# A change to a kernel

A Trainium2 kernel in Tile. Each change is traced through the code before it is run; then its result is given, and at the end why.

## The inputs

From the reference program:

~~~python
D_MODEL = 1024
BATCH = 1
SEQ = 256
DEPTH = 2
CTX_LEN = 256
GRID_W = 64
HEAD_DIM = 64
ATTN_WIDTH = D_MODEL // 2
SGU_WIDTH = D_MODEL // 4
FOURIER_WIDTH = D_MODEL // 4
MIX_WIDTH = ATTN_WIDTH + SGU_WIDTH + FOURIER_WIDTH
N_Q_HEADS = ATTN_WIDTH // HEAD_DIM
N_KV_HEADS = N_Q_HEADS // 4
KV_WIDTH = N_KV_HEADS * HEAD_DIM
SGU_HEAD_DIM = 64
N_SGU_HEADS = SGU_WIDTH // SGU_HEAD_DIM
FOURIER_GROUP_DIM = 64
N_FOURIER_GROUPS = FOURIER_WIDTH // FOURIER_GROUP_DIM
IN_WIDTH = ATTN_WIDTH + 2 * KV_WIDTH + 2 * SGU_WIDTH + FOURIER_WIDTH
Q_END = ATTN_WIDTH
K_END = Q_END + KV_WIDTH
V_END = K_END + KV_WIDTH
U_END = V_END + SGU_WIDTH
G_END = U_END + SGU_WIDTH
WINDOW = 128
BLOCK = 128
CHUNK = 128
D_FF = 4 * D_MODEL
ROPE_THETA = 10000.0
EPS = 1e-6
NEG_INF = -1e30
DEPTH_2 = 1
PLE_DIM = 256
LRU_WIDTH = D_MODEL
LRU_BLOCKS = 8
LRU_BLOCK = LRU_WIDTH // LRU_BLOCKS
CONV_WIDTH = 4
LRU_C = 8.0
LRU_A_MIN = 0.9
LRU_A_MAX = 0.999
GLA_HEADS = 4
GLA_RANK = 16
GLA_TAU = 16.0
def setup_inputs(seed=0):
    out = dict(first_inputs(seed))
    for name, value in second_inputs(seed + 1).items():
        if name != "x":
            out[name + "_2"] = value
    return out
def setup_inputs(seed=0):
    import zlib
    import numpy as np
    out = dict(_drawn_inputs(seed))
    spreads = {}
    factors = {'sink': 8.0,
     'b_sgu': 7.235,
     'g_sgu': 36.945,
     'ln2_g_2': 8.696,
     'ln2_b_2': 8.138,
     'w_ple_gate_2': 23.648,
     'b_ple_gate_2': 200.0,
     'p_2': 5.972,
     'w_ple_2': 5.931}
    for name, (base, spread) in spreads.items():
        noise = np.random.default_rng([zlib.crc32(name.encode()), seed]).standard_normal(out[name].shape)
        drawn = base * np.exp(spread * noise) if base else spread * noise
        out[name] = __import__('jax').numpy.asarray(drawn.astype(out[name].dtype))
    for name, factor in factors.items():
        out[name] = (out[name] * factor).astype(out[name].dtype)
    return out
~~~

## The kernel

This version passes the check below. Parts that the changes do not touch are left out, as marked.

~~~python
import math
from contextlib import ExitStack
import numpy as np
import concourse.bass as bass
import concourse.tile as tile
from concourse import mybir
from concourse._compat import with_exitstack
F32 = mybir.dt.float32
F32R = mybir.dt.float32r
BF16 = mybir.dt.bfloat16
U8 = mybir.dt.uint8
U32 = mybir.dt.uint32
I32 = mybir.dt.int32
AF = mybir.ActivationFunctionType
ALU = mybir.AluOpType
AX = mybir.AxisListType
PSUM = bass.MemoryType.PSUM
P = 128
D = 1024
S = 256
T = 512
KC = 8
NE = 32
CAP = 64
EPS = 1e-6
EPS5 = 1e-5
ALPHA = 2.0 ** 0.25
XS = (256, 512, 1)
CS = (0, 256, 0)
# ... lines 30 to 36 stand in the diff
for _name, _n in (
    ("g_pre_mix", 16), ("g_post_mix", 16), ("g_pre_ff", 16), ("g_post_ff", 16), ("g_mix", 16),
    ("b_ada", 96), ("conv_w", 32), ("conv_b", 8), ("lru_b_r", 8), ("lru_b_i", 8), ("lam", 8),
    ("gla_b", 4), ("gla_g", 2), ("ln1_g", 8), ("ln1_b", 8), ("ln2_g", 8), ("ln2_b", 8), ("g_sgu", 4),
):
    PRM[_name] = (_off, _n)
    _off += _n
NPRM = _off
def constants():
    f = np.float32
    out = {}
    out["ident"] = np.eye(P, dtype=f)
    rot = np.zeros((64, 64))
    for i in range(16):
        rot[i, 16 + i] = -1
        rot[16 + i, i] = 1
# ... lines 53 to 57 left out
    out["rotT"] = r2.astype(f)
    a = 2 * np.pi * ((np.arange(S)[:, None] * np.arange(S)[None, :]) % S) / S
    cs = np.concatenate([np.cos(a), np.sin(a)], 1) / 128.0
    dft_s = cs.reshape(2, P, 512).transpose(1, 0, 2).reshape(P, 1024)
    b = 2 * np.pi * ((np.arange(64)[:, None] * np.arange(64)[None, :]) % 64) / 64
# ... lines 63 to 66 left out
    out["dft"] = np.concatenate([dft_s, bd.transpose(1, 0, 2).reshape(P, 256)], 1).astype(f)
    row = np.repeat(np.arange(4), 64).astype(f)
    col = np.tile(np.arange(64), 4).astype(f)
    inv = f(10000.0) ** (-np.arange(16, dtype=f) / f(16))
    ar, ac = row[:, None] * inv[None], col[:, None] * inv[None]
    ang = np.concatenate([ar, ar, ac, ac], 1).astype(f)
    cosT = np.cos(ang).T
    sinT = np.sin(ang).T
    out["rope"] = np.ascontiguousarray(
        np.stack([np.concatenate([cosT, cosT]), np.concatenate([sinT, sinT])], 1)).astype(f)
    i = np.arange(P)[:, None]
    j = np.arange(P)[None, :]
    m = np.zeros((P, 896))
    m[:, 256:384] = np.where(j >= i, 0.0, -8e30)
    m[:, 768:896] = np.where(j <= i, 0.0, -8e30)
    out["amask"] = m.astype(f)
    gm = np.zeros((P, len(LEVELS), P), f)
    jj = np.arange(P)[:, None]
    ii = np.arange(P)[None, :]
    for n, L in enumerate(LEVELS):
        gm[:, n] = ((jj // (2 * L) == ii // (2 * L)) & (jj % (2 * L) < L) & (ii % (2 * L) >= L))
    out["gmask"] = gm
    sm = np.ones((P, 2, S))
    sm[:, 0, ::64] = 0
    sm[:, 1, ::128] = 0
    out["smask"] = sm.astype(f)
    out["lstrict"] = (np.arange(P)[:, None] < np.arange(P)[None, :]).astype(f)
    out["iota"] = np.concatenate([np.tile(np.arange(S), (P, 1)), np.arange(P)[:, None]], 1).astype(f)
    return out
def cols(v):
    v = np.asarray(v)
    return v.reshape(-1, P).T
def kmajor(w, n):
    k, m = w.shape
    return np.ascontiguousarray(w.reshape(k // P, P, m // n, n).transpose(2, 1, 0, 3))
def layout(i):
    A = {}
    ctx, x = i["ctx"][0], i["x"][0]
    A["xt"] = np.ascontiguousarray(np.concatenate([ctx, x]).reshape(T, KC, P).transpose(2, 1, 0))
    A["xtok"] = np.ascontiguousarray(np.concatenate([ctx, x]).reshape(4, P, D).transpose(1, 0, 2))
    gb = np.zeros((2, 2, P, 2, 512), np.float32)
    for l in range(2):
        for n, (sec, name) in enumerate(((2, "g_post_mix"), (5, "g_post_ff"))):
            for j in range(2):
                c = slice(512 * j, 512 * j + 512)
                at = 32 * j + 64 * n
                gb[l, n, at:at + 2, 0] = i["b_ada"][l][sec * D:sec * D + D][c]
# ... lines 114 to 120 left out
    def put(name, blocks):
        o, n = PRM[name]
        prm[:, o:o + n] = np.concatenate(blocks, 1)
    perm = np.concatenate([np.concatenate([np.arange(64) + 64 * g, np.arange(64) + 64 * (4 + g)]) for g in range(4)])
    mixp = np.concatenate([perm, np.arange(512, 1024)])
# ... lines 126 to 140 left out
    inp = np.concatenate([np.arange(512, 640), np.arange(640, 768), perm, np.arange(768, 1536)])
# ... lines 142 to 150 left out
    w2 = i["w_in_2"][0]
    sp = np.cumsum([0, 1024, 1024, 512, 512, 1024, 1024, 16, 1024, 1024])
    seg = [w2[:, sp[n]:sp[n + 1]] for n in range(9)]
    A["w_in2"] = np.concatenate([kmajor(seg[n], 256) for n in (2, 3, 0, 4, 1, 7, 8, 5)])
# ... lines 155 to 159 left out
    A["rows"] = np.stack([i[n][0] for n in ("ln1_g_2", "ln1_b_2", "ln2_g_2", "ln2_b_2", "b_ple_gate_2")]).reshape(40, P)
# ... lines 161 to 173 left out
class Emit:
    def __init__(self, tc, A, out, cap=CAP):
        self.tc, self.nc, self.A, self.out, self.cap = tc, tc.nc, A, out, cap
# ... lines 177 to 179 left out
    def run(self):
        with ExitStack() as top:
            tc = self.tc
            self.turn = 0
            self.w1 = self.ring(top, "w1", 4, "right")
            self.rings = [self.w1] * 4
            self.cst = top.enter_context(tc.tile_pool(name="cst", bufs=1, side="left"))
            with ExitStack() as sx:
                self.xp = sx.enter_context(tc.tile_pool(name="xp", bufs=1, side="left"))
                self.load_consts()
                with ExitStack() as s1:
                    self.tm = s1.enter_context(tc.tile_pool(name="tm1", bufs=2, side="left"))
                    self.c1 = s1.enter_context(tc.tile_pool(name="c1", bufs=1, side="left"))
                    self.yp = s1.enter_context(tc.tile_pool(name="yp", bufs=2, side="left"))
                    self.wh = s1.enter_context(tc.tile_pool(name="wh1", bufs=3, side="left"))
                    self.hp = s1.enter_context(tc.tile_pool(name="hp", bufs=2, side="left"))
                    self.block1(s1)
                self.keep = top.enter_context(tc.tile_pool(name="keep", bufs=1, side="right"))
                self.h1 = self.keep.tile([P, 2, D], F32, name="h1")
                self.bu = [self.keep.tile([P, 512], F32R, name="bu" + e) for e in ("hi", "lo")]
                self.oh0 = self.keep.tile([P, 2, 64], F32, name="oh0")
                s2, s5 = ExitStack(), ExitStack()
                self.late = s2.enter_context(tc.tile_pool(name="late", bufs=1, side="right"))
                self.tm = s2.enter_context(tc.tile_pool(name="tm2", bufs=2, side="right"))
                self.pg = top.enter_context(tc.tile_pool(name="pg", bufs=2, space=PSUM))
                self.ps = s2.enter_context(tc.tile_pool(name="ps2", bufs=3, space=PSUM))
                self.wh = s5.enter_context(tc.tile_pool(name="wh2", bufs=3, side="right"))
                with ExitStack() as s3:
                    self.b2 = s3.enter_context(tc.tile_pool(name="b2", bufs=1, side="left"))
                    self.block2()
            self.w2 = self.ring(top, "w2", 9, "left")
            yp = s5.enter_context(tc.tile_pool(name="y2", bufs=1, side="right"))
            self.y2 = [yp.tile([P, KC, S], F32R, name="y" + e) for e in ("hi", "lo")]
            self.todo = self.ahead()
            self.block2_gates()
            self.block2_out()
            s5.close()
            self.w3 = self.ring(top, "w3", 5, "left")
# ... lines 218 to 225 stand in the diff
        pool = st.enter_context(self.tc.tile_pool(name=name, bufs=n, side=side))
        return pool
    def const(self, name, shape, dt=F32, pool=None, q=None):
        t = (pool or self.cst).tile(shape, dt, name="c_" + name)
        (q or self.nc.scalar).dma_start(t, self.A[name])
        return t
    def load_consts(self):
        nc, A, cst = self.nc, self.A, self.cst
        self.xT = self.xp.tile([P, KC, T], F32, tag="x", name="xT")
        self.cc = self.const("cc", [P, KC, 2], q=nc.sync)
        self.ident = self.const("ident", [P, P], q=nc.sync)
        self.prm = self.const("prm", [P, NPRM], q=nc.sync)
        self.ones = cst.tile([P, P], F32, name="ones")
        nc.vector.memset(self.ones, 1.0)
        self.nhalf = cst.tile([P, 1], F32, name="nhalf")
        nc.vector.memset(self.nhalf, -0.5)
        self.rk = cst.tile([P, 2, NE], F32, name="rk")
        self.G = cst.tile([P, 2, NE], F32, name="G")
        self.GT = cst.tile([NE, S], F32, name="GT")
        self.sp = cst.tile([P, 8], F32, name="sp")
# ... lines 246 to 249 left out
        self.perm = cst.tile([P, NE], F32, name="perm")
        self.pi = cst.tile([1, NE], I32, name="pi")
    def block1(self, s1):
        nc, A = self.nc, self.A
        tc = self.tc
        for l, streams in enumerate(((XS, CS), (XS,))):
            with ExitStack() as sm:
                ma = sm.enter_context(tc.tile_pool(name="ma%d" % l, bufs=1, side="left"))
# ... lines 258 to 269 left out
                mx = sm.enter_context(tc.tile_pool(name="mx%d" % l, bufs=1, side="left"))
# ... lines 271 to 273 left out
            with tc.tile_pool(name="pso%d" % l, bufs=2, space=PSUM) as po, ExitStack() as sl:
                if l == 0:
                    self.ut = s1.enter_context(tc.tile_pool(name="ut", bufs=2, side="left"))
                self.lt = sl.enter_context(tc.tile_pool(name="lt%d" % l, bufs=1, side="left"))
# ... lines 278 to 281 left out
    def begin(self):
        nc, A, tc = self.nc, self.A, self.tc
        with ExitStack() as s0:
            ws = s0.enter_context(tc.tile_pool(name="ws", bufs=3, side="left"))
# ... lines 286 to 315 left out
            def fin(k):
                e, pf = ev[:, k % 2 * S:k % 2 * S + S], self.aux()
                for b in range(2):
                    self.mm(pf[:, 2 * b:2 * b + 2], e[:, b * P:b * P + P], self.sel)
# ... lines 320 to 335 left out
            with tc.manual_schedule():
# ... lines 337 to 346 left out
                self.rotT = self.const("rotT", [P, P], pool=self.c1, q=nc.sync)
                self.rope = self.const("rope", [P, 2, S], pool=self.c1, q=nc.sync)
# ... lines 349 to 372 left out
                for m in range(4):
# ... lines 374 to 377 left out
                    elif m == 1:
# ... lines 379 to 423 left out
    def slot(self, pool=None):
        if pool is None:
            pool = self.rings[self.turn % len(self.rings)]
            self.turn += 1
# ... lines 428 to 439 left out
    def halves(self, raw, cut, pools=None):
        k, n = raw.shape[1:]
        out = []
        for j in range(2):
            r = raw[:, j * k // 2:(j + 1) * k // 2, :] if cut == 0 else raw[:, :, j * n // 2:(j + 1) * n // 2]
            shape = [P] + list(r.shape[1:])
            pool = pools[j] if pools else self.wh
# ... lines 447 to 539 left out
    def rows(self, l, n, streams):
# ... lines 541 to 547 left out
        for st in streams:
            r = out[st[2]] = self.lt.tile([P, D], F32, tag="grow", name="grow", bufs=2)
            for j in range(2):
# ... lines 551 to 554 left out
                nc.scalar.activation(r[:, 512 * j:512 * j + 512], p, AF.Copy, scale=float(D) ** 0.5)
# ... lines 556 to 576 left out
    def scaled(self, t, u, z):
# ... lines 578 to 585 left out
        nc.vector.tensor_scalar(u[:, a], x[:, a], z[:, 3:4], float(D) ** 0.5, op0=ALU.mult, op1=ALU.mult)
        nc.vector.tensor_scalar(z[:, 2:3], z[:, 3:4], float(D) ** 0.5, None, op0=ALU.mult)
# ... lines 588 to 608 left out
    def ada_setup(self):
# ... lines 610 to 619 left out
        self.sel = cst.tile([P, 2], F32, name="sel")
        nc.vector.tensor_reduce(self.sel, self.ident.rearrange("p (j c) -> p c j", j=4)[:, 0:2, :], axis=AX.X, op=ALU.add)
# ... lines 622 to 696 left out
    def tick(self, n=1):
        for _ in range(n):
            next(self.todo, None)
# ... lines 700 to 705 left out
    def mixers(self, l, mx, h, m, order):
        nc, A = self.nc, self.A
# ... lines 708 to 716 left out
        tick = self.tick
# ... lines 718 to 727 left out
        def q():
            for c in range(2):
                w = self.weight(A["w_in"][l, 1 + c], 1)
                tick(2)
# ... lines 732 to 783 left out
        for n in range(1, 9):
            run["t%d" % n] = lambda n=n: tick(n)
# ... lines 786 to 801 left out
    def outs(self, l, streams):
        with ExitStack() as so:
            own = so.enter_context(self.tc.tile_pool(name="wo%d" % l, bufs=5, side="left"))
            w, run = {}, iter(())
            G = self.rows(l, 0, streams)
# ... lines 807 to 927 left out
    def ff(self, l, streams):
        tc, nc, A, h = self.tc, self.nc, self.A, self.h
# ... lines 930 to 932 left out
        with tc.tile_pool(name="ffp%d" % l, bufs=2, side="left") as fp:
# ... lines 934 to 961 left out
            def down(g):
                a = at[g]
                for c in range(2):
                    w = self.weight(A["w_ff2"][l, g, c], 0)
                    if both:
                        self.tick(2 if c == 0 or g == NG - 2 else 1)
# ... lines 968 to 976 left out
            def last():
# ... lines 978 to 987 left out
                if both:
                    self.tick(9)
                run = iter(())
# ... lines 991 to 1019 left out
            for g in range(NG - 1):
                if g > 0 or not both:
                    up(g + 1, lo, hi)
                if g == NG - 3:
                    G = self.rows(l, 1, streams)
# ... lines 1025 to 1027 left out
    def block2(self):
        tc, nc, A, bp = self.tc, self.nc, self.A, self.b2
        self.early = [self.load(A["w_in2"][c]) for c in range(3)]
        q = nc.sync
        wg = self.const("w_glr", [P, KC, 16], pool=bp, q=q)
        gw = bp.tile([16, 512], F32, tag="E", name="gw")
        q.dma_start(gw, A["gla_w"])
        sm = self.const("smask", [P, 2, S], pool=bp, q=q)
        def b4(name, bufs=1):
# ... lines 1037 to 1071 left out
        nc.scalar.activation(t1, t1, AF.Exp, scale=-1.0)
        nc.scalar.activation(t1, t1, AF.Ln, bias=1.0)
        nc.vector.scalar_tensor_tensor(zb, zb, 0.0, t1, op0=ALU.min, op1=ALU.subtract)
        for hd in range(4):
            nc.vector.tensor_tensor_scan(b64[:, hd, :], sm[:, 0, :], zb[:, hd, :], 0.0, op0=ALU.mult, op1=ALU.add)
            nc.vector.tensor_tensor_scan(b128[:, hd, :], sm[:, 1, :], zb[:, hd, :], 0.0, op0=ALU.mult, op1=ALU.add)
        lw = bp.tile([P, 2, 8, P], F32, tag="b8", name="lw", bufs=2)
        nc.sync.dma_start(lw, A["lru_w"])
        cw, cb = self.pr("conv_w"), self.pr("conv_b")
        def conv(m, p):
            xp = bp.tile([P, S + 4], F32, tag="xp", name="xp", bufs=2)
            nc.gpsimd.memset(xp[:, 0:4], 0.0)
            nc.scalar.activation(xp[:, 4:], p, AF.Copy)
            o = xc[:, m, :]
            nc.vector.tensor_scalar(o, xp[:, 1:1 + S], cw[:, m:m + 1], cb[:, m:m + 1], op0=ALU.mult, op1=ALU.add)
            for j in range(1, 4):
                nc.vector.scalar_tensor_tensor(o, xp[:, 1 + j:1 + j + S], cw[:, 8 * j + m:8 * j + m + 1], o,
                                               op0=ALU.mult, op1=ALU.add)
        proj(conv, 4)
        self.io = self.const("iota", [P, S + 1], pool=self.keep, q=nc.sync)
        gf = bp.tile([P, len(LEVELS), P], F32, tag="K", name="gf", bufs=4)
        nc.sync.dma_start(gf, A["gmask"])
        gm = bp.tile([P, len(LEVELS), P], U8, name="gm")
        nc.scalar.activation(gm, gf, AF.Copy)
        self.lru(b4, lw, xc, ya)
        scores = self.gla(b4, q_, k_, b64, b128, gm)
        v = bp.tile([P, 2, D], F32, tag="b8", name="v", bufs=2)
        for c in range(4):
            w = self.weight(A["w_in2"][self.n2], 0)
            self.n2 += 1
            for t in range(2):
                p = self.bank()[:, :256]
                self.gemm_r(p, w, h, t * P)
                nc.scalar.activation(v[:, t, 256 * c:256 * c + 256], p, AF.Copy)
        graw = self.xp.tile([P, KC, S], F32, tag="x", name="graw")
        proj(lambda m, p: nc.scalar.activation(graw[:, m, :], p, AF.Copy), 4)
        self.gla_out(b4, scores, v)
        for m in (0, 4):
            g = graw[:, m:m + 4, :]
            nc.scalar.activation(g, g, AF.Gelu_apprx_tanh)
            nc.vector.tensor_mul(ya[:, m:m + 4, :], ya[:, m:m + 4, :], g)
        self.split(self.const("b_up", [P, 512], pool=self.late, q=nc.sync), *self.bu)
# ... lines 1114 to 1130 left out
    def block2_gates(self):
# ... lines 1132 to 1138 left out
        def step(evac):
            for c in range(4):
                self.proj(lambda m, p: evac(2 * c + m, p), 1)
                self.tick()
        self.tick(4)
        step(times(ya, AF.Sigmoid))
        step(times(o, AF.Sigmoid))
        yh, yl = self.y2
        def silu(m, p):
            t = self.tm.tile([P, S], F32, tag="nt", name="sg")
            nc.scalar.activation(t, p, AF.Sigmoid)
            u = self.tm.tile([P, S], F32, tag="nf", name="su")
            nc.vector.tensor_mul(u, p, t)
            nc.gpsimd.tensor_mul(u, o[:, m, :], u)
            nc.vector.tensor_add(u, ya[:, m, :], u)
            self.split(u, yh[:, m, :], yl[:, m, :])
        step(silu)
        t = self.tm.tile([1, 4], F32, tag="r", name="ex", bufs=6)
# ... lines 1157 to 1163 stand in the diff
        for e in range(2):
            for k in range(KC):
                self.W[e][0].append(self.up_chunk(NE - 1 - e, k, next(pools)()))
                yield
            for c in range(4):
                self.W[e][1].append(self.dn_chunk(NE - 1 - e, c, next(pools)()))
                yield
    def hsplit(self, name):
        return tuple(self.late.tile([P, KC, S], F32R, tag="H", name=name + e, bufs=2) for e in ("hi", "lo"))
    def block2_out(self):
        nc, A = self.nc, self.A
        yh, yl = self.y2
        xt = self.h1
        for nh in range(2):
            pt = [self.bank(), self.bank()]
            for kh in range(2):
                w = self.weight(A["w_out2"][kh, nh], 0)
                if nh == 1 and kh == 1:
                    self.tick(4)
# ... lines 1183 to 1193 left out
    def block2_end(self):
        nc, lp, xt = self.nc, self.late, self.h1
        hT = lp.tile([P, KC, S], F32, tag="H", name="h1T", bufs=2)
        route = self.router(lp, hT)
# ... lines 1198 to 1200 left out
        for t in range(2):
            self.norm_tok(xt[:, t, :], xt[:, t, :])
            for c in range(2):
# ... lines 1204 to 1206 left out
                for b in range(4):
                    k = 4 * c + b
                    o, i = hT[:, k, t * P:t * P + P], p[:, b * P:b * P + P]
# ... lines 1210 to 1299 left out
    def lru(self, b4, lw, xc, ya):
        nc, sp = self.nc, self.sp
        br, bi = self.pr("lru_b_r"), self.pr("lru_b_i")
        rs, us = [], []
        for half in range(2):
# ... lines 1305 to 1307 left out
            for m in range(4):
# ... lines 1309 to 1314 left out
                nc.vector.tensor_scalar(r[:, m, :], r[:, m, :], sp[:, g:g + 1], None, op0=ALU.mult)
# ... lines 1316 to 1331 left out
    def decay(self):
# ... lines 1333 to 1335 left out
        e, w, w2, s, mn = (z[:, 8 * i:8 * i + 8] for i in range(5))
# ... lines 1337 to 1341 left out
        nc.vector.tensor_mul(w2, w, w)
        nc.vector.tensor_scalar(s, w2, 1.0 / 19, 1.0 / 17, op0=ALU.mult, op1=ALU.add)
        for m in (15, 13, 11, 9, 7, 5, 3, 1):
            nc.vector.tensor_mul(s, s, w2)
# ... lines 1346 to 1348 left out
        nc.vector.scalar_tensor_tensor(self.sp, s, 16.0, mn, op0=ALU.mult, op1=ALU.subtract)
    def router(self, bp, hT):
        nc, A = self.nc, self.A
        wr = self.const("w_router", [P, KC, NE], pool=bp)
        ls = self.const("lstrict", [P, P], pool=bp)
        io = bp.tile([P, NE], F32, name="iorev")
        nc.vector.tensor_scalar(io, self.io[:, 0:NE], -1.0, float(NE - 1), op0=ALU.mult, op1=ALU.add)
# ... lines 1356 to 1361 left out
        m8 = self.m8 = self.keep.tile([P, 2, 8], F32, name="m8")
        oh = self.oh = self.keep.tile([P, 2, 4, NE], F32, name="ohr")
        yield
        for t in range(2):
            pl = self.aux()[:, 0:NE]
            for k in range(KC):
                self.mm(pl, hT[:, k, t * P:t * P + P], wr[:, k, :], k == 0, k == KC - 1)
# ... lines 1369 to 1372 left out
            nc.vector.tensor_tensor(oh[:, t], io[:, None, :].to_broadcast([P, 4, NE]),
                                    xf[:, t, 0:4, None].to_broadcast([P, 4, NE]), op=ALU.is_equal)
            nc.vector.tensor_reduce(M[:, t, :], oh[:, t].rearrange("p k e -> p e k"), axis=AX.X, op=ALU.add)
# ... lines 1376 to 1380 left out
        rk = self.rk
        nc.vector.scalar_tensor_tensor(rk.rearrange("p t e -> p (t e)"), pr[:, 0:2 * NE], 1.0,
                                       M.rearrange("p t e -> p (t e)"), op0=ALU.add, op1=ALU.mult)
        nc.vector.tensor_scalar(rk, rk, -1.0, None, op0=ALU.add)
        for t in range(2):
            nc.vector.tensor_scalar(self.oh0[:, t, :], self.io[:, 0:64], rk[:, t, 0:1], None, op0=ALU.is_equal)
# ... lines 1387 to 1391 left out
    def gates(self, mp, pt):
        nc, m8, oh, G = self.nc, self.m8, self.oh, self.G
        g4 = mp.tile([P, 2, 8], F32, tag="g4", name="g4", bufs=1)
        nc.vector.tensor_scalar(g4[:, :, 4:5], m8[:, :, 0:1], -1.0, None, op0=ALU.mult)
        for t in range(2):
# ... lines 1397 to 1399 left out
            nc.vector.tensor_mul(oh[:, t], oh[:, t], g4[:, t, 0:4, None].to_broadcast([P, 4, NE]))
            nc.vector.tensor_reduce(G[:, t, :], oh[:, t].rearrange("p k e -> p e k"), axis=AX.X, op=ALU.add)
# ... lines 1402 to 1404 left out
    def order(self, mp):
        nc, rk, G, num, perm, io = self.nc, self.rk, self.G, self.num, self.perm, self.io
        z = mp.tile([P, 512], F32, tag="gc", name="oz", bufs=1)
        u = mp.tile([P, 512], F32, tag="uc", name="ou", bufs=1).bitcast(U32)
# ... lines 1409 to 1413 left out
        nc.vector.tensor_scalar(at, io[:, 0:NE], 2.0, c8[:, 0:1], op0=ALU.subtract, op1=ALU.is_equal)
        am = u[:, 32:64]
        nc.vector.tensor_copy(am, at)
        nc.vector.tensor_scalar(perm, io[:, 0:NE], -1.0, float(NE - 1), op0=ALU.mult, op1=ALU.add)
        nc.vector.tensor_copy(z[:, 402:403], perm[:, BIG:BIG + 1])
        nc.vector.copy_predicated(perm, am, z[:, 402:403].to_broadcast([P, NE]))
        nc.vector.tensor_scalar(perm[:, BIG:BIG + 1], c8[:, 0:1], -1.0, float(NE - 3), op0=ALU.mult, op1=ALU.add)
        nc.vector.tensor_copy(self.pi, perm[0:1, :])
        nc.vector.tensor_copy(both[:, 0:2, :], rk)
# ... lines 1423 to 1430 left out
        nc.vector.tensor_copy(rk[:, :, 1:], both[:, 0:2, 1:])
        nc.vector.tensor_copy(G[:, :, 1:], both[:, 2:4, 1:])
        cum, cnt = self.cum, both[:, 4, :]
        nc.vector.tensor_scalar(n, cnt, float(self.cap), None, op0=ALU.is_gt)
        for b in range(2, -(-S // self.cap)):
            nc.vector.scalar_tensor_tensor(n, cnt, float(self.cap * b), n, op0=ALU.is_gt, op1=ALU.add)
# ... lines 1437 to 1442 left out
    def dn_chunk(self, e, c, pool=None):
        return self.load(self.A["w_down"][e][2 * c * P:2 * c * P + 2 * P, :].rearrange("(i p) d -> p i d", p=P), pool)
    def start(self, sel, pool=None):
        a = (pool or self.tm).tile([P, 4, 64], F32R, tag="sel", name="sel", bufs=1)
        self.nc.gpsimd.tensor_copy(a, sel.to_broadcast([P, 4, 64]))
        pu = [self.gbank() for g in range(2)]
        for g in range(2):
            for i, b in enumerate(self.bu):
                self.mm(pu[g], a[:, 2 * g:2 * g + 2, :].rearrange("p h s -> p (h s)"), b, i == 0, False)
        return pu
    def moe(self, st):
        tc, nc, A, C = self.tc, self.nc, self.A, self.cap
        mp = st.enter_context(tc.tile_pool(name="moe", bufs=2, side="right"))
        mc = st.enter_context(tc.tile_pool(name="moec", bufs=1, side="right"))
        pa = st.enter_context(tc.tile_pool(name="pacc", bufs=1, space=PSUM))
        ps = st.enter_context(tc.tile_pool(name="pmoe", bufs=2, space=PSUM))
# ... lines 1459 to 1465 stand in the diff
        W = {e: (up.__getitem__, dn.__getitem__) for e, (up, dn) in self.W.items()}
        acc = [[pa.tile([P, 512], F32, name="acc%d%d" % (t, hh)) for hh in range(2)] for t in range(2)]
        g1, b1 = self.pr("ln1_g"), self.pr("ln1_b")
        rows = self.const("rows", [40, P], pool=mc)
        def row(i, h):
            p = aux()
            for k in range(4):
                j = 8 * i + 4 * h + k
                self.mm(p[:, k * P:k * P + P], self.ident[:40, j:j + 1].to_broadcast([40, P]), rows)
# ... lines 1475 to 1486 stand in the diff
                for j in range(2):
                    for t in range(2):
                        self.mm(p[:, j * w:j * w + w], self.h1[:, t, (k + j) * P:(k + j) * P + P], oh[:, t, :],
                                t == 0, t == 1)
                a, b = slice(k, k + 1), slice(k + 1, k + 2)
                nc.scalar.activation(xg[:, k, :], p[:, 0:w], AF.Identity, scale=g1[:, a], bias=b1[:, a])
                nc.vector.tensor_scalar(xg[:, k + 1, :], p[:, w:2 * w], g1[:, b], b1[:, b], op0=ALU.mult, op1=ALU.add)
                yield
        def gathered(rk, n):
            out = []
            for _ in gather(rk, n, out):
                pass
            return out[0]
        pend = []
        def scatter():
            while pend:
                gT, y, first, last = pend.pop(0)
                for t in range(2):
                    for h in range(2):
                        self.mm(acc[t][h], gT[64 * h:64 * h + 64, t * P:t * P + P], y[64 * h:64 * h + 64, :], first, last)
        def block(sets, W, pu, nxt, first=False, last=False, out=None, mid=None):
            up, dn = W
            gTs, aTs = [], []
            for (rk, G, xg, o), sel in zip(sets, nxt):
                for k in range(KC):
                    wk = up(k)
                    for g in range(2):
                        for h in range(2):
                            self.mm(pu[g][64 * h:64 * h + C, :], xg[:, k, o:o + C],
                                    wk[:, g * D + h * 512:g * D + h * 512 + 512], False, k == KC - 1)
                self.pinned = out is None
                scatter()
                gc = mp.tile([P, 512], F32, tag="gc", name="gc", bufs=1)
                sg = mp.tile([P, 512], F32, tag="sg", name="sg", bufs=1)
                uc = mp.tile([P, 512], F32, tag="uc", name="uc", bufs=1)
                nc.vector.tensor_scalar(gc, pu[0], 7.0, None, op0=ALU.min)
                nc.vector.tensor_scalar(uc, pu[1], 7.0, -7.0, op0=ALU.min, op1=ALU.max)
                nc.scalar.activation(sg, gc, AF.Sigmoid, scale=1.702)
                nc.vector.scalar_tensor_tensor(uc, uc, 1.0, gc, op0=ALU.add, op1=ALU.mult)
                nc.vector.tensor_mul(uc, uc, sg)
                if sel is not None:
                    pu = self.start(sel)
                go = mp.tile([P, 2, 2, 64], F32, tag="go", name="go", bufs=1)
                pg = aux()
                for t in range(2):
# ... lines 1532 to 1538 stand in the diff
                    mid(0)
                p = aux()
                for c in range(4):
                    self.tr(p[:, c * P:c * P + P], uc[:, c * P:c * P + P])
                if mid:
                    mid(1)
                self.pinned = False
                aT = mp.tile([P, 4, 2, 64], F32, tag=("aT", "gc")[len(aTs)], name="aT", bufs=1)
                nc.scalar.activation(aT.rearrange("p c h s -> p (c h s)"), p, AF.Copy)
                aTs.append(aT)
            pds = [aux() for _ in sets]
            for k in range(KC):
                wk = dn(k // 2) if k % 2 == 0 else wk
                for aT, pd in zip(aTs, pds):
                    for h in range(2):
                        self.mm(pd[64 * h:64 * h + 64, :], aT[:, k % 4, k // 4, :],
                                wk[:, (k % 2) * D + 512 * h:(k % 2) * D + 512 * h + 512], k == 0, k == KC - 1)
            for i, (gT, pd) in enumerate(zip(gTs, pds)):
                y = mp.tile([P, 512], F32, tag=("aT", "sg")[i], name="y", bufs=1)
                nc.vector.tensor_copy(y, pd)
                if out is None:
                    pend.append((gT, y, first, last))
                    continue
                for t in range(2):
                    for h in range(2):
                        po = self.gbank()
                        self.mm(po, gT[64 * h:64 * h + 64, t * P:t * P + P], y[64 * h:64 * h + 64, :])
                        d = out[:, t, 512 * h:512 * h + 512]
                        nc.vector.tensor_add(d, d, po)
            return pu
        wg = {}
        def gates(h):
            for k in range(2):
                wg[k, h] = self.load(A["w_gate"][k, h], w1, True)
        def ahead(e):
            ev = nc.values_load(self.pi[0:1, e:e + 1], engines=[mybir.EngineType.SP], min_val=0, max_val=NE - 1)
            if e == NE - 1:
                n = len(self.rings)
                self.rings = [self.rings[(self.turn + i) % n] for i in range(n)]
# ... lines 1578 to 1584 stand in the diff
            if e == NE - 1:
                gates(0)
            W[e] = up.__getitem__, dn.__getitem__
        def rest(num_items):
            num = mc.tile([P, 4], F32, name="num")
            ctr, ei, exi, off = (num[:, i:i + 1] for i in range(4))
            w, b = mc.tile([P, NE], F32, name="wsel"), mc.tile([P, NE], F32, name="bsel")
            rg = mc.tile([P, 2, 2], F32, name="rg")
            sel = mc.tile([P, 4, 1], F32, name="sel")
            idx = mc.tile([1, 1], I32, name="idx")
            nc.vector.memset(ctr, 0.0)
            exm = mc.tile([P, NE], F32, name="exm")
            nc.vector.tensor_copy(exm, self.ex)
            nc.vector.tensor_scalar(exm[:, BIG:BIG + 1], exm[:, BIG:BIG + 1], -1.0, None, op0=ALU.add)
            def pick(out, src):
                nc.vector.tensor_mul(b, src, w)
                nc.vector.tensor_reduce(out, b, axis=AX.X, op=ALU.add)
            def item():
                nc.vector.tensor_scalar(b, self.ex, ctr, None, op0=ALU.is_gt)
                nc.vector.scalar_tensor_tensor(w, self.cum, ctr, b, op0=ALU.is_gt, op1=ALU.subtract)
                pick(ei, self.perm)
                nc.vector.tensor_copy(idx, ei[0:1, :])
                pick(exi, exm)
                nc.vector.tensor_sub(off, ctr, exi)
                nc.vector.tensor_scalar(off, off, 1.0, float(C), op0=ALU.add, op1=ALU.mult)
                for t in range(2):
                    pick(rg[:, 0, t:t + 1], self.rk[:, t, :])
                    pick(rg[:, 1, t:t + 1], self.G[:, t, :])
                nc.vector.tensor_scalar(rg[:, 0, :], rg[:, 0, :], off, None, op0=ALU.subtract)
                for q in range(4):
                    nc.vector.tensor_scalar(sel[:, q, :], ei, float(NE * q), io[:, S:S + 1], op0=ALU.add,
                                            op1=ALU.is_equal)
            item()
            with tc.For_i(0, num_items, 1):
                ev = nc.values_load(idx[0:1, 0:1], engines=[mybir.EngineType.SP], min_val=0, max_val=NE - 1)
                rk = rg[:, 0, :, None]
                block([(rk, rg[:, 1, :, None], gathered(rk, 1), 0)], (lambda k: self.up_chunk(ev, k, w2), lambda c: self.dn_chunk(ev, c, w2)),
                      self.start(sel), (None,), out=x2)
                nc.vector.tensor_scalar(ctr, ctr, 1.0, None, op0=ALU.add)
                item()
        def tail():
            wl, r0, r1, pw = (self.slot(w3) for _ in range(4))
            nc.sync.dma_start(wl, A["w_ple"].rearrange("p a b -> p (a b)"))
            nc.sync.dma_start(r1[:NE, 0:D], A["b_down"])
            pt = self.slot(w4)[:, 0:2 * S].rearrange("p (k s) -> p k s", k=2)
            nc.sync.dma_start(pt, A["p_t"])
            x2 = self.slot(w4).rearrange("p (t d) -> p t d", t=2)
# ... lines 1632 to 1638 stand in the diff
                    s = slice(512 * h, 512 * h + 512)
                    p = row(i, h)
                    for t in range(2):
                        if i == 0:
                            nc.vector.scalar_tensor_tensor(x2[:, t, s], self.h1[:, t, s], ALPHA, p, op0=ALU.mult, op1=ALU.mult)
                        else:
                            nc.vector.scalar_tensor_tensor(x2[:, t, s], p, ALPHA, x2[:, t, s], op0=ALU.mult, op1=ALU.add)
                    yield
            for t in range(2):
                for h in range(2):
                    self.mm(acc[t][h], self.GT[:, t * P:t * P + P], r1[:NE, 512 * h:512 * h + 512], False, False)
                yield
            for i in range(3):
                for h in range(2):
                    nc.scalar.activation(rw[i][:, 512 * h:512 * h + 512], row(2 + i, h), AF.Copy)
                    yield
            for t in range(2):
                for h in range(2):
                    p = aux()
                    for k in range(2):
                        self.mm(p, pt[:, k, t * P:t * P + P], wl[:, k * D + 512 * h:k * D + 512 * h + 512], k == 0, k == 1)
                    nc.scalar.activation(pw[:, t, 512 * h:512 * h + 512], p, AF.Copy)
                    yield
        p = aux()
        for t in range(2):
            for h in range(2):
                self.mm(p[64 * h:64 * h + 64, :], self.oh0[:, t, :], self.h1[:, t, 512 * h:512 * h + 512], t == 0, t == 1)
        r = mp.tile([P, 512], F32, tag="sg", name="r", bufs=1)
        nc.scalar.activation(r[:, 0:256], p[:, 0:256], AF.Copy)
        nc.vector.tensor_copy(r[:, 256:512], p[:, 256:512])
# ... lines 1669 to 1675 stand in the diff
            if k % 2:
                nc.vector.tensor_scalar(xg[:, k, :], p[:, i:i + C], g1[:, a], b1[:, a], op0=ALU.mult, op1=ALU.add)
            else:
                nc.scalar.activation(xg[:, k, :], p[:, i:i + C], AF.Identity, scale=g1[:, a], bias=b1[:, a])
        self.gates(mp, aux())
        self.order(mp)
        sp = mc.tile([P, 4, NE], F32, name="sp")
        for q in range(4):
            nc.vector.tensor_scalar(sp[:, q, :], self.perm, float(NE * q), io[:, S:S + 1], op0=ALU.add, op1=ALU.is_equal)
        rb = mc.tile([P, 2, 1], F32, name="rb")
        nc.vector.tensor_scalar(rb, self.rk[:, :, BIG:BIG + 1], -float(C), None, op0=ALU.add)
        nx, e0, kept, last = [], 0, [], tail()
        for e in range(NE):
# ... lines 1689 to 1700 stand in the diff
                for _ in range(2 - n if e > TAIL else 0):
# ... lines 1702 to 1712 stand in the diff
                xb = gathered(rb, 1)
            if e == TAIL:
                num = nc.values_load(self.cnt[0:1, 0:1], min_val=0, max_val=4 * S // (C + 1))
        scatter()
        rw, pw, x2 = kept
        rest(num)
# ... lines 1719 to 1725 stand in the diff
            tc.keep_in_program_order(i)
        def add(t):
            n = x2[:, t, :]
            for h, c in enumerate(ss):
                keep(nc.vector.tensor_add(n[:, c], n[:, c], acc[t][h]))
        def moments(t):
            n, z = x2[:, t, :], zs[t]
            for h, c in enumerate(ss):
                keep(nc.vector.bn_stats(z[:, 6 * h:6 * h + 6], n[:, c]))
            keep(nc.vector.bn_aggr(z[:, 12:14], z[:, 0:12].rearrange("p (a b) -> p a b", b=6)))
            keep(nc.vector.tensor_scalar(z[:, 14:15], z[:, 13:14], EPS5, None, op0=ALU.add))
            nc.gpsimd.tensor_tensor(z[:, 14:15], z[:, 14:15], self.nhalf, op=ALU.pow)
        def norm(t):
            n, z = x2[:, t, :], zs[t]
            for c in ss:
                keep(nc.vector.tensor_scalar(n[:, c], n[:, c], z[:, 12:13], z[:, 14:15], op0=ALU.subtract, op1=ALU.mult))
        def turn(t):
            n = x2[:, t, :]
            for c in range(2):
# ... lines 1745 to 1747 left out
                for b in range(4):
                    k = 4 * c + b
                    keep(nc.scalar.activation(hT[t][:, k, :], p[:, b * P:b * P + P], AF.Identity,
                                              scale=self.pr("ln2_g")[:, k:k + 1], bias=self.pr("ln2_b")[:, k:k + 1]))
        def finish(t):
            for c in ss:
                keep(nc.vector.tensor_mul(x2[:, t, c], x2[:, t, c], rw[0][:, c]))
                keep(nc.vector.tensor_add(x2[:, t, c], x2[:, t, c], rw[1][:, c]))
# ... lines 1756 to 1758 left out
        def low(out, f, hi):
            keep(nc.vector.tensor_sub(out, f, hi.bitcast(F32)))
        def gates_hi(h):
            for k in range(2):
                wr[k, h] = pair(w2), pair(w2)
                keep(nc.scalar.activation(wr[k, h][0], wg[k, h], AF.Copy))
# ... lines 1765 to 1768 left out
        def halves(t, pool):
            hr[t] = pair(pool).rearrange("p (a k s) -> a p k s", a=2, k=KC)
            keep(nc.scalar.activation(hr[t][0], hT[t], AF.Copy))
            low(hr[t][1], hT[t], hr[t][0])
        def gate(t, h, a, b, p=None):
# ... lines 1774 to 1776 left out
            for k in range(KC):
                s = slice((k % 4) * 512 + a, (k % 4) * 512 + b)
                if t + h == 0:
                    self.mm(p, hT[t][:, k, :], wg[k // 4, h][:, s], k == 0, k == KC - 1)
                    if k == 3:
                        turn(1)
# ... lines 1783 to 1789 left out
        def give(t, h, a, b, p, biased=False):
            s = slice(512 * h + a, 512 * h + b)
            z = mp.tile([P, 512], F32, tag=("sg", "uc", "gc")[(t + 2 * h + (a > 0)) % 3], name="z", bufs=1)[:, 0:b - a]
# ... lines 1793 to 1803 left out
        turn(0)
# ... lines 1805 to 1814 left out
        halves(1, w3)
        gates_hi(1)
        halves(0, w2)
# ... lines 1818 to 1830 left out
    A = {n: nc.dram_tensor(n, a.shape, mybir.dt.from_np(a.dtype), kind="ExternalInput").ap() for n, a in arrays.items()}
# ... lines 1832 to 1836 left out
~~~

## The check

Each version is built for the chip and then run in the instruction-level simulator with its race detector on. The run must end, and the outputs must be finite and agree with the reference within bounds. A version can fail by a data race, a semaphore race, a deadlock, NaN or inf, wrong values, a read of memory that it has not written, or a refusal by the build. The simulator fills memory that was never written with NaN and refuses most reads of bytes that still belong to an earlier tile. Tile gives a tile its slot at its first write; tiles of one tag take their slots in the order in which the code first writes them, while other ready work may be reordered; a deadlock over slots is found when the kernel is built. The race detector takes semaphore waits and drains, with what follows from them, as order. Queue order serves between TensorE's matmuls and transposes, except in the row-tile case below; on another engine it does not order a compute instruction's write after an earlier compute instruction's read, whatever the distance. It also counts as data races, when nothing orders them, two engines on one PSUM bank and 32-partition quadrant, reads included; two matmuls from different row tiles of one tiling mode into one bank and quadrant; and two Pool instructions in which different Q7 cores both read or both write the same 16 partitions, the cores being counted from each operand's start partition. A wait on an engine's compute instruction covers its earlier compute instructions. Most reads of SBUF or PSUM bytes last written under another tensor's name are refused, padding included.

## Change 1, to the kernel above

~~~diff
--- before.py
+++ after.py
@@ -30,7 +30,7 @@
 ORDER = ("t2 a2 d t4 a3 t2 a0 t2 a1 t2 t1 u t1 g t2 f dft sx fx sc fc m1x m2x m0x m1c m2c m0c",
          "small q u b kv a2 t2 g t2 f dft a3 t2 sx fx m1x m2x m0x")
 BIG = 13
-TAIL = 24
+TAIL = 22
 LEVELS = (64, 32, 16, 8, 4, 2, 1)
 PRM = {}
 _off = 0
@@ -218,8 +218,8 @@
             self.tick(5)
             self.block2_end()
             s2.close()
-            self.w4 = self.ring(top, "w4", 2, "left")
-            self.tick(2)
+            self.w4 = self.ring(top, "w4", 3, "left")
+            self.tick(3)
             with ExitStack() as s4:
                 self.moe(s4)
     def ring(self, st, name, n, side):
@@ -1157,7 +1157,7 @@
         nc.scalar.activation(t[:, 0:1], self.ident[0:1, 0:1], AF.Exp)
     def ahead(self):
         w1, w2, w3, w4 = (lambda: self.w1), (lambda: self.w2), (lambda: self.w3), (lambda: self.w4)
-        pools = iter([w2] * 9 + [w1] * 4 + [w3] * 5 + [w4] * 2 + [w2] * 4)
+        pools = iter([w2] * 9 + [w1] * 4 + [w3] * 5 + [w4] * 3 + [w2] * 3)
         self.W = {0: ([], []), 1: ([], [])}
         for _ in range(7):
             yield
@@ -1459,7 +1459,7 @@
         self.ps = ps
         self.tm = mp
         w1, w2, w3, w4 = self.w1, self.w2, self.w3, self.w4
-        self.rings, self.turn = [w2] * 5 + [w1] * 4 + [w3] * 5 + [w4] * 2 + [w2] * 4, 0
+        self.rings, self.turn = [w2] * 6 + [w1] * 4 + [w3] * 5 + [w4] * 3 + [w2] * 3, 0
         def aux():
             return ps.tile([P, 512], F32, tag="aux", name="aux", bufs=2)
         io, bu = self.io, self.bu
@@ -1475,12 +1475,12 @@
             return p
         def gather(rk, n, out):
             w = n * C
-            oh = mp.tile([P, 2, 3 * C], F32, tag="oh", name="oh", bufs=1)[:, :, :w]
+            oh = mp.tile([P, 2, 2 * C], F32, tag="oh", name="oh", bufs=1)[:, :, :w]
             for t in range(2):
                 nc.vector.tensor_tensor(oh[:, t, :].rearrange("p (e s) -> p e s", e=n),
                                         io[:, None, 0:C].to_broadcast([P, n, C]),
                                         rk[:, t, :, None].to_broadcast([P, n, C]), op=ALU.is_equal)
-            xg = mp.tile([P, KC, 3 * C], F32, tag="xg", name="xg")[:, :, :w]
+            xg = mp.tile([P, KC, 2 * C], F32, tag="xg", name="xg")[:, :, :w]
             out.append(xg)
             for k in range(0, KC, 2):
                 p = aux()
@@ -1532,7 +1532,7 @@
                     nc.vector.tensor_scalar(go[:, t, :, :C], io[:, None, 0:C].to_broadcast([P, 2, C]),
                                             rk[:, t, :], G[:, t, :], op0=ALU.is_equal, op1=ALU.mult)
                     self.tr(pg[:, t * P:t * P + P], go[:, t].rearrange("p a b -> p (a b)"))
-                gT = mp.tile([P, S], F32, tag="gT", name="gT")
+                gT = mp.tile([P, S], F32, tag=("gT", "go")[len(gTs)], name="gT", bufs=1)
                 nc.scalar.activation(gT, pg[:, 0:S], AF.Copy)
                 gTs.append(gT)
                 if mid:
@@ -1578,7 +1578,7 @@
                 self.rings, self.turn = [r for r in self.rings if r is not w1], 0
             up = []
             for k in range(KC):
-                if e == TAIL and k == 5:
+                if e == TAIL and k == 1:
                     next(last)
                 up.append(self.up_chunk(ev, k))
             dn = [self.dn_chunk(ev, c) for c in range(4)]
@@ -1632,7 +1632,7 @@
             pw = pw.rearrange("p (t d) -> p t d", t=2)
             rw = (r0[:, 0:D], r0[:, D:2 * D], r1[:, D:2 * D])
             kept.extend((rw, pw, x2))
-            self.rings, self.turn = [w3] + [w2] * 9 + [w1] * 4, 0
+            self.rings, self.turn = [w3] + [w4] + [w2] * 9 + [w1] * 4, 0
             yield
             for i in range(2):
                 for h in range(2):
@@ -1669,7 +1669,7 @@
         p = aux()
         for c in range(4):
             self.tr(p[:, c * P:c * P + P], r[:, c * P:c * P + P])
-        xg = mp.tile([P, KC, 3 * C], F32, tag="xg", name="xg")[:, :, :C]
+        xg = mp.tile([P, KC, 2 * C], F32, tag="xg", name="xg")[:, :, :C]
         for k in range(KC):
             i = P * (k % 4) + 64 * (k // 4)
             a = slice(k, k + 1)
@@ -1689,12 +1689,10 @@
             sets = [(self.rk[:, :, e:e + 1], self.G[:, :, e:e + 1], xg, (e - e0) * C)]
             if e == BIG:
                 sets.append((rb, sets[0][1], xb, 0))
-            if e == 0:
-                more = gather(self.rk[:, :, 1:4], 3, nx)
-            elif e % 3 == 2 and e + 2 < NE:
-                n = min(3, NE - e - 2)
-                more = gather(self.rk[:, :, e + 2:e + 2 + n], n, nx)
-            steps = 2 if e == 0 else (1, 0, 1)[e % 3]
+            if e % 2 == 0 and e + 1 < NE:
+                n = min(2, NE - e - 1)
+                more = gather(self.rk[:, :, e + 1:e + 1 + n], n, nx)
+            steps = 2 if e % 2 == 0 else 0
             def mid(n):
                 for _ in range(steps):
                     next(more, None)
@@ -1702,11 +1700,11 @@
                     next(last, None)
             nxt = [sp[:, :, i:i + 1] for i in [e] * (len(sets) - 1) + [e + 1] if i < NE]
             self.pu = block(sets, W.pop(e), self.pu, nxt or (None,), e == 0, e == NE - 1, mid=mid)
-            if e % 3 == 0 and e + 1 < NE:
+            if e % 2 == 0 and e + 1 < NE:
                 xg, e0 = nx[0], e + 1
                 nx = []
             if e == 0:
-                self.tick(4)
+                self.tick(3)
             elif e < NE - 1:
                 ahead(e + 1)
             if e == BIG - 1:
@@ -1719,7 +1717,7 @@
         gates(1)
         for _ in last:
             pass
-        hT = [mp.tile([P, KC, 3 * C], F32, tag="xg", name="h2T")[:, :, 0:P] for t in range(2)]
+        hT = [mp.tile([P, KC, 2 * C], F32, tag="xg", name="h2T")[:, :, 0:P] for t in range(2)]
         zs = [mp.tile([P, 16], F32, tag="bn", name="bn", bufs=2) for t in range(2)]
         ss = [slice(512 * h, 512 * h + 512) for h in range(2)]
         def keep(i):
~~~

### Trace

1. The hunks.
 - `TAIL` goes from 24 to 22.
 - w4 gets 3 slots, with `self.tick(3)`.
 - `ahead`'s pools become 9+4+5+3+3.
 - The moe rings become `[w2]*6+[w1]*4+[w3]*5+[w4]*3+[w2]*3`.
 - `oh`, `xg` and `h2T` shrink from 3*C to 2*C columns.
 - `gT` gets tag "gT" or "go", with bufs=1.
 - Tail entry moves to k == 1, and the tail rings gain one `[w4]`.
 - The gather cadence becomes two experts per even e, with steps 2 or 0.
 - `tick(4)` becomes `tick(3)` at e == 0.

2. Do the first two experts' loads match the slots? There are 24 chunks: w2 takes e0 u0..u7 and d0, w1 takes d1..d3 and e1 u0, w3 takes u1..u5, w4 takes u6, u7 and d0, and w2 takes d1..d3. The pool list counts 9+4+5+3+3 = 24. The three w4 loads match `tick(3)`. The last three reuse w2 slots whose readers are in block 0, and the `tick(3)` that issues them comes after block 0. Closed.

3. Steady ring: 6+4+5+3+3 = 21, which equals 9+4+5+3 slots. After the three late w2 loads, six w2 slots remain (e0 u3..u7, d0), so the leading `[w2]*6` is the oldest-first order. `ahead(e + 1)` follows `block` e in code, so every replaced chunk has its readers already written. Closed.

4. Tail entry. Experts 2..21 issue 20*12 = 240 loads, and k = 0 of expert 22 makes 241. 241 mod 21 = 10 = 6+4, exactly the first w3 position. The tail takes four w3 and two w4 tiles, leaving one of each. w2 continues with 3+6 = 9 in order, then the 4 of w1. `[w3] + [w4] + [w2]*9 + [w1]*4` fits these counts.

5. Can late first writes of tail tiles lock? `pt` is written by DMA at once; `x2` is first written in block 23. Between them w4 receives 22's u2, then 23's u5 (11 loads leave turn 11, so 23 runs w1*4, w3, w4). `x2` then needs 22's u2 released, whose readers are in block 22. `r0` and `pw` on w3 wait in the same way only on earlier blocks' chunks. No cycle.

6. Last expert: 11+8*12 = 107 loads, and 107 mod 15 = 2. The rotation gives w2*9, w1*4, w3, w4; without w1 that is 11 entries. Expert 31 needs 12, so d3 waits for u0's w2 slot. Block 31's u0 matmuls need only u0, so d3 gets its slot. `gates(0)` then uses w1, which expert 31 avoids. Closed.

7. Tail progress: `2 - n` gives 2+1 = 3 steps per block for e = 23..31, 27 in all, against 16 remaining yields. The GT matmuls fall at steps 5 and 6, in block 24, after acc was started in block 0 and before its last scatter. Closed.

8. Gather, first trips. At e = 0 it starts experts 1 and 2; mid(0) and mid(1) make four `next` calls for k = 0, 2, 4, 6. All eight k rows are written, then e0 = 1. e = 1 reads offset 0 and e = 2 reads offset 64, while experts 3 and 4 are gathered. At e = 30, n = 1 gathers expert 31 and e0 = 31. Every column read was written.

9. `BIG` = 13. After block 12, xg covers 13 and 14, and `xb` takes the other "xg" slot, whose last readers were in block 12. Block 13 has steps 0. Block 14's gather takes `xb`'s slot after block 13's readers. `p` uses 2*128 = 256 columns of 512. `h2T[:, :, 0:P]` needs 128 = 2*64 columns, exactly the new width.

10. `gT` with one slot: `pend` keeps it until the next block's `scatter()`, which comes before the next `gT` write in code. In block 13 the second set's `go` is transposed into `pg`, then gT1 takes the "go" slot; its reader is block 14's scatter, ahead of block 14's `go`. Tag order go0, go1, gT1 is consistent. Shapes are 2*2*64 = 256 and S = 256 floats, so the sizes agree.

11. Space. `x2` as (t d) with t = 2 makes a ring slot 2048 floats, 8192 bytes. w4 adds 8192. Savings are oh 512, xg 2*2048 = 4096 and gT 1024, total 5632. Net growth is 2560 bytes. Is there room? The Trainium skill's SBUF page gives 224 KiB less 16 KiB of scratch, about 208 KiB, or 212992 bytes.

12. Live during moe:
 - Rings: 21*8192 = 172032, leaving 40960.
 - cst, printed tiles only, taking `sel` to be one of them: cc 64, ident 512, prm 282*4 = 1128, ones 512, nhalf 4, rk 256, G 256, GT 1024, sp 32, perm 128, pi 128, sel 8. Sum 4052.
 - keep: h1 8192, bu 4096, oh0 512, iota 1028, m8 64, ohr 1024. Sum 14916.
 - moe: oh 1024, xg 8192, gc/sg/uc 6144, go 1024, gT 1024, aT 2048, sel 1024, bn 128, g4 64. Sum 20672.
 - moec: rows 512, num 16, w and b 256, rg 16, sel 16, idx 4, exm 128, sp 512, rb 8. Sum 1468.
 The four come to 41108, which is 148 bytes over 40960.

13. Is anything counted that is not live? `xp`, `late`, `tm2`, `wh2` and `y2` are closed and not counted. cst and keep belong to `top`. Tiles held outside the printed lines, such as `self.ex` and `self.cum` (32 columns each), add at least 256 more, and padding adds further. The earlier version on the same count is 2560 lower, about 2.1 to 2.4 KiB under the limit, so it fits. The figure of 208 KiB is given as approximate, and the carveout used by this build is not printed.

14. Weighing. Rings, gather order, tag sharing and tail entry all close; the riskiest of these is gT1 in the "go" slot, closed by `scatter()` standing before the next `go`. The space total exceeds the stated limit before unseen tiles are added, and a build that finds no room would stop before any run. The forecast is a refusal by the build for lack of SBUF, with doubt only over the exact limit.

Verdict before the run: the build refuses it (chance of passing: 42 in 100).

### Result

The version was refused by the build.

~~~text
ValueError: Not enough space for pool "moec" with 1.53125 kb per partition, max_allocated=0 in MemoryType.SB. There was 0.65625 kb per partition left
  Pool allocated at kernel.py:1456
  line 1832, in kernel: Emit(tc, A, out).run()
  line 181, in run: with ExitStack() as top:
~~~

## Trying a fix

Step 12 found this: the space runs out. The message's 1.53125 kb is step 12's moec list with each tile padded to 32 bytes, 1568 bytes; 0.65625 kb, 672 bytes, remained. A repair must free 896 bytes. Letting `go` and the second `gT` share tag "sel" frees 1024.

~~~diff
--- before.py
+++ after.py
@@ -1527,5 +1527,5 @@
                 if sel is not None:
                     pu = self.start(sel)
-                go = mp.tile([P, 2, 2, 64], F32, tag="go", name="go", bufs=1)
+                go = mp.tile([P, 2, 2, 64], F32, tag="sel", name="go", bufs=1)
                 pg = aux()
                 for t in range(2):
@@ -1533,5 +1533,5 @@
                                             rk[:, t, :], G[:, t, :], op0=ALU.is_equal, op1=ALU.mult)
                     self.tr(pg[:, t * P:t * P + P], go[:, t].rearrange("p a b -> p (a b)"))
-                gT = mp.tile([P, S], F32, tag=("gT", "go")[len(gTs)], name="gT", bufs=1)
+                gT = mp.tile([P, S], F32, tag=("gT", "sel")[len(gTs)], name="gT", bufs=1)
                 nc.scalar.activation(gT, pg[:, 0:S], AF.Copy)
                 gTs.append(gT)
~~~

The pool fits with 128 bytes spare. In each set `start(sel)` reads its tile before `go` is written, and `go` is transposed before the second `gT`. Block 14's `scatter()` reads that `gT` before the next `start(sel)`, so the shared slot makes no cycle. All three tiles are 1024 bytes and fully written. The remaining risk is a left-out SBUF pool or a ring fault that the refusal hid. Chance of passing: 80 in 100.

The patched version passed the check.

The run confirms that the pools fit and that the check finds no fault in the shared slot; the patched version was not run on a chip. The patch cures the shortage and keeps the whole change except the tag names. It adds order: `go` now waits for the matmuls that read `sel`, and the next `sel` waits for `go`'s transposes or the second `gT`'s scatter.

## Why change 1 failed

Pools open together must fit in one partition, each tile rounded up to 32 bytes. The message shows the limit, and its size for `moec` matches that rounding; the Trainium skill's SBUF page gives about 208 KiB as the usable size.

The change grows the total by 2560 bytes. Before it, 1664 bytes stayed free after the last pool, 896 fewer than the growth.

On a chip. The build refuses this version, so no program exists and nothing reaches a chip.

The trace in hindsight. The forecast was right. Steps 11 and 12 decided it: growth of 2560 bytes, then a sum over the limit with `moec` in it. Step 12's "148 bytes over" counts printed tiles without padding; the real shortage is 896.

Step 13 is false in "about 2.1 to 2.4 KiB under the limit": the earlier version had 1664 bytes, about 1.6 KiB. Step 13 also rested on left-out lines for `self.ex` and `self.cum`, and left the exact limit open; the message settles that it was passed.

Step 7 is wrong in a detail that changes nothing: block 0's products wait in `pend`, so the first matmul into `acc` is issued by `scatter()` in block 1, which is still ahead of block 24. The patched version ran the rings, the gather order and the tail entry for the first time, and the check found no second fault.

To carry over. When a change adds slots or enlarges tiles, even if it shrinks others to pay, add up every pool open at once in bytes: for each tag, its largest tile rounded up to 32, times its `bufs`. Compare the total with the usable size, or the net growth with the spare left after the last pool.
